# A change to a kernel

A Trainium2 kernel in raw Bass. Each change is traced through the code before it is run; then its result is given, and at the end why.

## The inputs

From the reference program:

~~~python
D_MODEL = 1024
BATCH = 1
SEQ = 1024
DEPTH = 1
N_MEM = 256
D_MIX = D_MODEL
RET_WIDTH = D_MIX // 2
RET_HEADS = 4
RET_HEAD_DIM = RET_WIDTH // RET_HEADS
POOL_WIDTH = D_MIX - RET_WIDTH
POOL_WINDOWS = (2, 4, 8, 16)
POOL_GROUP = POOL_WIDTH // len(POOL_WINDOWS)
IN_COLS = 4 * RET_WIDTH + POOL_WIDTH
CHUNK = 128
ROPE_BASE = 10000.0
XA_HEADS = 4
XA_HEAD_DIM = D_MODEL // XA_HEADS
D_FF = ((8 * D_MODEL // 3 + 255) // 256) * 256
CONV_WIDTH = 3
EPS = 1e-6
DEPTH_2 = 2
N_A_LAYERS = DEPTH_2 // 2
N_B_LAYERS = DEPTH_2 - N_A_LAYERS
HEAD_DIM = 128
GDN_HEADS = D_MODEL // HEAD_DIM
GDN_DK = HEAD_DIM
GDN_DV = HEAD_DIM
GDN_WIDTH = GDN_HEADS * HEAD_DIM
CONV_K = 4
CHUNK_2 = 64
FOX_HEADS = D_MODEL // HEAD_DIM
FOX_WIDTH = FOX_HEADS * HEAD_DIM
Q_BLOCK = 128
_drawn_inputs = setup_inputs
def setup_inputs(seed=0):
    out = dict(first_inputs(seed))
    for name, value in second_inputs(seed + 1).items():
        if name != "x":
            out[name + "_2"] = value
    return out
def setup_inputs(seed=0):
    import zlib
    import numpy as np
    out = dict(_drawn_inputs(seed))
    spreads = {}
    factors = {'ret_gn_g': 5.262,
     'xa_norm_g': 8.0,
     'mem_norm_g': 8.0,
     'ffn_norm_g': 3.037,
     'ffn_conv_b': 6.038,
     'kv_k_norm_2': 3.038,
     'fox_q_norm_2': 4.098}
    for name, (base, spread) in spreads.items():
        noise = np.random.default_rng([zlib.crc32(name.encode()), seed]).standard_normal(out[name].shape)
        drawn = base * np.exp(spread * noise) if base else spread * noise
        out[name] = __import__('jax').numpy.asarray(drawn.astype(out[name].dtype))
    for name, factor in factors.items():
        out[name] = (out[name] * factor).astype(out[name].dtype)
    return out
~~~

## The kernel

This version passes the check below. Parts that the changes do not touch are left out, as marked.

~~~python
import math
from contextlib import ExitStack
import numpy as np
import concourse.bass as bass
from concourse import mybir
F32 = mybir.dt.float32
F32R = mybir.dt.float32r
I32 = mybir.dt.int32
ALU = mybir.AluOpType
ACT = mybir.ActivationFunctionType
AX_X = mybir.AxisListType.X
P = 128
S = 1024
D = 1024
KT = D // P
HALF = 512
NB = S // P
EPS = 1e-6
N_MEM = 256
RET_HEADS, RET_DH = 4, 128
XA_HEADS, XA_DH = 4, 256
# ... lines 22 to 26 left out
GDN_HEADS, GDN_DK = 8, 128
FOX_HEADS, FOX_D = 8, 128
# ... lines 29 to 32 left out
T_RET = 0
# ... lines 34 to 41 left out
T_GDN = T_FF + 2 * PAIRS + 2 * FF_STEPS
T_GO = T_GDN + 4 * GDN_HEADS
T_FOX = T_GO + KT
T_FO = T_FOX + 4 * FOX_HEADS
FO_A = 3
# ... lines 47 to 57 left out
    at = {slab: i for i, slab in enumerate(order + [(m, KT - 1) for m in FINAL])}
# ... lines 59 to 69 left out
FO_TURN, FO_SLABS, FO_GROUPS = half_plan(FO_A)
FO_TILES = (len(FO_SLABS) + KT - 1) // KT
T_END = T_FO + FO_TILES
# ... lines 73 to 77 left out
EV_FOX = EV_GO + KT
EV_FO = EV_FOX + 4 * FOX_HEADS
# ... lines 80 to 92 left out
VEC_COLS = _n
# ... lines 94 to 108 left out
def shape_constants():
    i = np.arange(P)
    row, col = i[:, None], i[None, :]
# ... lines 112 to 122 left out
def build(nc, w_stream, x_t, mem_t, positions, vecs, rows, small_w, pool_w, consts, x_spill, c_rows, out):
    ctx = ExitStack()
    with ctx:
        def sb(name, shape, dt=F32):
            return ctx.enter_context(nc.sbuf_tensor(name, shape, dt))
        def sem(name):
            return ctx.enter_context(nc.semaphore(name))
        raw = [sb(f"w_raw{i}", [P, KT, P]) for i in range(2)]
        whi = [sb(f"w_hi{i}", [P, KT, P], F32R) for i in range(2)]
        wlo = [sb(f"w_lo{i}", [P, KT, P], F32R) for i in range(2)]
        const = sb("const", [P, CONST_COLS])
        vec = sb("vec", [P, VEC_COLS])
# ... lines 135 to 138 left out
        tiny = sb("tiny", [P, 16, 64])
        stat = sb("stat", [P, 32])
# ... lines 141 to 145 left out
        eps, unit_col = sb("eps", [P, 1]), sb("unit_col", [P, 1])
        both_g = sb("both_g", [P, KT])
        sum_w = sb("sum_w", [P, KT, 2])
        hhi = sb("h_hi", [P, KT, S], F32R)
        hlo = sb("h_lo", [P, KT, S], F32R)
# ... lines 151 to 159 left out
        H = sb("head", [P, 4, S])
        N = sb("norm", [P, 4, S])
        with nc.sbuf_tensor("yt", [P, KT, S], F32) as yt:
# ... lines 163 to 190 left out
        B_T, B_W = pool_flat[:, 0:SQ], pool_flat[:, SQ:2 * SQ]
# ... lines 192 to 208 left out
        POOL_U, POOL_B = [X[:, 5 * S + i * W_POOL:5 * S + (i + 1) * W_POOL] for i in range(2)]
        POOL_C, POOLED = Nf[:, 0:W_POOL], Nf[:, W_POOL:W_POOL + S]
        FP = S + 2
        gp = [ctx.enter_context(nc.psum_tensor(f"gemm{i}", [P, S], F32)) for i in range(2)]
        ps = [ctx.enter_context(nc.psum_tensor(f"small{i}", [P, S], F32)) for i in range(2)]
        pa, pb = ps[0][:, :], ps[1][:, :]
# ... lines 215 to 221 left out
        def ck(ap, n):
            return ap[:, n * P:(n + 1) * P]
        def over(ap, n):
            return ap.rearrange("p (a c) -> p a c", a=1).broadcast_to([P, n, P])
        ident, ones, triu = cn("ident"), cn("ones"), cn("triu")
        w_loaded = [sem(f"w_loaded{i}") for i in range(2)]
        vec_loaded, const_loaded = sem("vec_loaded"), sem("const_loaded")
# ... lines 229 to 231 left out
        w_gained, w_hi_done, w_split = sem("w_gained"), sem("w_hi_done"), sem("w_split")
        small_step, small_split = sem("small_step"), sem("small_split")
        eps_set = sem("eps_set")
        pe_slot = sem("pe_slot")
        tile_out, tile_added = sem("tile_out"), sem("tile_added")
        sq_ready, sq_added = sem("sq_ready"), sem("sq_added")
# ... lines 238 to 269 left out
        gd_kdec, v_turned, gd_vb = sem("gd_kdec"), sem("v_turned"), sem("gd_vb")
# ... lines 271 to 273 left out
        ch_ks, ch_r, ch_vn_mm, ch_vn, ch_s_mm, ch_s = (sem("ch_ks"), sem("ch_r"), sem("ch_vn_mm"), sem("ch_vn"),
# ... lines 275 to 277 left out
        share_mm, share_added = sem("share_mm"), sem("share_added")
# ... lines 279 to 283 left out
        RET, GDN, FOX = RET_HEADS, GDN_HEADS, FOX_HEADS
        NMIX, NMEM, NXA, NFF, NFIN, NGDN, NGP, NFOX, NFP = range(9)
# ... lines 286 to 288 left out
        HMIX, HRET, HMEM, HXA, HXO, HFF, HGDN, HGO, HFOX, HFO = range(10)
        Y_GDN, Y_FOX = RET, RET + GDN
        PLANES_ZERO = 32
        F_MM, F_OUT, F_E, F_READY = 2, 2, 2, 1
        C_MM, C_MOVED = 2, 16
# ... lines 294 to 300 stand in the diff
        POOL_AT = (36, 46, 60)
        SUM_PE = 4
# ... lines 303 to 309 stand in the diff
            late = 1 if w == XA_HEADS else 0
            return 1, 10 + late, 13 + late
        def xo_groups(s):
            for (a, first), (b, last) in zip(XO_STEPS, XO_STEPS[1:]):
                if a <= s <= b:
                    return first + (last - first) * (s - a) // (b - a)
# ... lines 316 to 327 left out
            return chain_at(w) + 3 * NB if w else 45
        def beside(w, s):
            return s + RISE.get(w, 0) % 3
# ... lines 331 to 337 stand in the diff
                    if (c == 1 and k == KT - 2 if f is None else k == KT - 1)]
        def rows_of(flat, h):
            return flat.rearrange("(h n) t -> h (n t)", n=NB)[h:h + 1].broadcast_to([P, S])
        def store_rows(engine, flat, src):
            return engine.dma_start(flat.rearrange("(h n) t -> n h t", n=NB), src)
# ... lines 343 to 348 stand in the diff
        def squares(j, k):
            if j == NMIX:
# ... lines 351 to 360 left out
        GDN_TILE = (1, 0, 2, 3)
# ... lines 362 to 365 left out
        def _(sp):
            sp.dma_start(raw[0][:, :, :], w_stream[0]).then_inc(w_loaded[0], 16)
            for k in range(KT):
                if k == 1:
                    sp.dma_start(raw[1][:, :, :], w_stream[1]).then_inc(w_loaded[1], 16)
                sp.dma_start(xres[:, k, :], x_t[k]).then_inc(x_loaded[k], 16)
            def load_pair(i):
                for t in range(2):
                    sp.wait_ge(w_split, 2 * i + t - 1)
                    sp.dma_start(raw[t][:, :, :], w_stream[2 * i + t]).then_inc(w_loaded[t], 16)
# ... lines 376 to 379 left out
            for n in range(T_FOX - T_GDN):
                t, src = T_GDN + n, T_GDN + n
                if t < T_GO:
                    src = T_GDN + n // 4 * 4 + GDN_TILE[n % 4]
                sp.wait_ge(w_split, t - 1)
                sp.dma_start(raw[t % 2][:, :, :], w_stream[src]).then_inc(w_loaded[t % 2], 16)
# ... lines 386 to 405 left out
                if n == 5 or (n % 4 == 2 and 0 < h < GDN):
# ... lines 407 to 412 left out
                    if h:
                        sp.wait_ge(ch_vn_mm, NB * h)
# ... lines 415 to 423 left out
            for n, runs in enumerate(FO_PIECES):
                t = T_FO + n
                sp.wait_ge(w_split, t - 1)
                for e, i, width in runs:
                    sp.dma_start(raw[t % 2][:, e:e + width, :],
                                 w_stream[T_FO + i // KT][:, i % KT:i % KT + width, :]).then_inc(w_loaded[t % 2], 16)
            for k in range(KT):
                sp.wait_ge(tile_added, 3 * KT + k + 1)
                sp.dma_start(out[k][:, half(0)], xres[:, k, half(0)]).then_inc(stored, 16)
        @block.gpsimd
# ... lines 434 to 440 stand in the diff
                nc.gpsimd.tensor_tensor(whi[d][:, :, :], raw[s][:, :, :], unit, ALU.mult).then_inc(w_hi_done, 1)
            def split_slot(t, s, turn, into=None, behind=False):
                d = s if into is None else into
                hi_slot(t, s, turn, d)
                pool.wait_ge(w_hi_done, t + 1)
                if behind:
                    pool.wait_ge(w_split, t)
                nc.gpsimd.tensor_tensor(wlo[d][:, :, :], raw[s][:, :, :], whi[d][:, :, :].bitcast(F32),
# ... lines 449 to 455 stand in the diff
                pool.dma_start(dst, src).then_inc(const_loaded, 16)
            pool.wait_ge(vec_loaded, 16)
            pool.wait_ge(const_loaded, 64)
            fcols = small_raw[:, :, N_AB:N_SMALL]
            gain = vec[:, VEC_AT["kv_g"]:VEC_AT["kv_g"] + KT].rearrange("p (k a) -> p k a", a=1)
            nc.gpsimd.tensor_tensor(fcols, fcols, gain.broadcast_to([P, KT, FOX]), ALU.mult).then_inc(small_step, 1)
            pool.wait_ge(small_step, 1)
            for c, width in ((0, N_AB), (N_AB, FOX)):
                nc.gpsimd.tensor_copy(small_hl[:, :, 2 * c:2 * c + width], small_raw[:, :, c:c + width]).then_inc(small_step, 1)
            pool.wait_ge(small_step, 3)
            for c, width in ((0, N_AB), (N_AB, FOX)):
                nc.gpsimd.tensor_tensor(small_hl[:, :, 2 * c + width:2 * (c + width)], small_raw[:, :, c:c + width],
                                        small_hl[:, :, 2 * c:2 * c + width].bitcast(F32), ALU.subtract).then_inc(small_split, 1)
            def split_pair(i):
                for s in range(2):
                    pool.wait_ge(pe_slot, 2 * i + s - 1)
                    split_slot(2 * i + s, s, i + 1)
# ... lines 473 to 495 left out
            pool.wait_ge(xa_probs, 2 * XA_HEADS - 1)
# ... lines 497 to 511 left out
            def fox_gain(i, j):
                t, s, name = T_FOX + j, j % 2, ("kv_g", "fox_g", "kv_g", "fox_g")[j]
                gain = vec[:, VEC_AT[name]:VEC_AT[name] + KT].rearrange("p (k a) -> p k a", a=1)
                pool.wait_ge(w_loaded[s], 32 * i + 16 * (t // 2 + 1))
                nc.gpsimd.tensor_tensor(raw[s][:, :, :], raw[s][:, :, :], gain.broadcast_to([P, KT, P]),
                                        ALU.mult).then_inc(w_gained, 1)
            def fox_split(i, j):
# ... lines 519 to 521 left out
                nc.gpsimd.tensor_tensor(whi[s][:, :, :], raw[s][:, :, :], unit, ALU.mult).then_inc(w_hi_done, 1)
                pool.wait_ge(w_hi_done, 4 * i + (t + 1))
                nc.gpsimd.tensor_tensor(wlo[s][:, :, :], raw[s][:, :, :], whi[s][:, :, :].bitcast(F32),
                                        ALU.subtract).then_inc(w_split, 1)
# ... lines 526 to 530 left out
            for k in range(KT):
                pool.wait_ge(h_hi_done, KT * HFOX + k + 1)
                nc.gpsimd.tensor_tensor(hlo[:, k, :], xres[:, k, :], hhi[:, k, :].bitcast(F32), ALU.subtract).then_inc(h_lo_done, 1)
# ... lines 534 to 548 left out
        def _(pe):
            mm = nc.tensor.matmul
            def dot3(dst, w_hi, w_lo, a_hi, a_lo, first, last):
                mm(dst, w_hi, a_hi, start=first, stop=False)
                mm(dst, w_hi, a_lo, start=False, stop=False)
                return mm(dst, w_lo, a_hi, start=False, stop=last)
            def gemm_tile(t, b, a_hi, a_lo, width, fresh=None, among=None, s0=0, held=None, frees=False):
                d = b if held is None else held
                pe.wait_ge(w_split, t + 1)
                for k in range(KT):
                    if fresh is not None:
                        pe.wait_ge(h_lo_done, KT * fresh + k + 1)
                    for c in range(0, width, HALF):
                        w = min(HALF, width)
                        last = dot3(gp[b][:, c:c + w], whi[d][:, k, :], wlo[d][:, k, :],
                                    a_hi[:, k, c:c + w], a_lo[:, k, c:c + w], k == 0, k == KT - 1)
                        if k == KT - 1 and c + w == width:
                            last.then_inc(pe_slot, 1)
                        elif frees and c + w == width:
# ... lines 568 to 576 stand in the diff
                        if b and second is not None:
                            pe.wait_ge(*second)
                    for c in range(2):
                        at = slice(c * HALF, (c + 1) * HALF)
                        d = held[b]
                        last = dot3(gp[b][:, at], whi[d][:, k, :], wlo[d][:, k, :], a_hi[:, k, at], a_lo[:, k, at],
                                    k == 0, k == KT - 1)
                        if k == KT - 1 and c:
                            last.then_inc(pe_slot, 1)
                        if among is not None:
                            among(n)
                        n += 1
            def early_group(t0, prod, i, n_k, out):
                m, k, c = i // (2 * n_k), i % (2 * n_k) // 2, i % 2 * HALF
                if k == c == 0:
                    pe.wait_ge(w_split, t0 + m + 1)
# ... lines 593 to 603 left out
            def part_groups(t0, prod, order, ev, lo, hi):
                for i in range(lo, hi):
                    slab, c = i // 2, i % 2 * HALF
                    (m, k), b = order[slab], slab // KT % 2
                    if c == 0:
                        if slab % KT == 0:
                            pe.wait_ge(w_split, t0 + slab // KT + 1)
# ... lines 611 to 617 left out
                    if c and k == KT - 2 and m < PART:
                        last.then_inc(share_mm, 1)
            def last_shares(t0, prod, ev, n):
                pe.wait_ge(w_split, t0 + KT)
                pe.wait_ge(h_lo_done, KT * (prod + 1))
                for f, m in enumerate(FINAL):
# ... lines 624 to 630 left out
                    last.then_inc(pe_slot if f == KT - 1 else share_mm, 1)
            def half_groups(lo, hi):
                for i in range(lo, hi):
# ... lines 634 to 636 left out
                    first = k == 0 or (f is not None and m < FO_A)
                    done = (k == KT - 2) if f is None else (k == KT - 1)
                    if fresh_tile:
                        pe.wait_ge(w_split, T_FO + slab // KT + 1)
                    if f is None:
                        b = m % 2
                        if first and c == 0:
                            pe.wait_ge(tile_out, EV_FO + m - 1)
                    else:
                        b = (FO_A + f) % 2
                        if first and f < 2:
                            pe.wait_ge(tile_out, EV_FO + FO_A + f - 1)
                        if c and first and f < 2:
                            pe.wait_ge(sq_added, SQ_FP + KT - 2)
                        elif first and f >= 2 and FO_TURN[f - 2] < FO_A:
                            pe.wait_ge(share_added, FO_ADDED + FO_A * c + FO_TURN[f - 2] + 1)
                        elif first and f >= 2:
                            pe.wait_ge(tile_out, EV_FO + FO_A + (KT - FO_A) * c + FO_TURN[f - 2] - FO_A + 1)
                    pe.wait_ge(h_lo_done, KT * HFO + (k + 1 if k < KT - 1 else KT + c))
                    head = mm(gp[b][:, at], whi[d][:, e, :], hhi[:, k, at], start=first, stop=False)
                    if fresh_tile and slab:
                        head.then_inc(pe_slot, 1)
                    mm(gp[b][:, at], whi[d][:, e, :], hlo[:, k, at], start=False, stop=False)
                    last = mm(gp[b][:, at], wlo[d][:, e, :], hhi[:, k, at], start=False, stop=done)
                    if i == len(FO_GROUPS) - 1:
                        last.then_inc(pe_slot, 1)
                    elif done and (f is not None or c == 1):
# ... lines 664 to 672 stand in the diff
                for n in range(4 * c, 4 * c + 4):
                    last = nc.tensor.transpose(ck(pa, n), R_TMP[:, n:n + 1].broadcast_to([P, P]), ident)
                last.then_inc(norm_wide, 1)
            def token_sums(dst, src):
                for n in range(NB):
                    last = mm(dst[:, n:n + 1], ck(src, n), ones[:, 0:1], start=True, stop=True)
# ... lines 679 to 683 left out
            def norm_sum(j, width=S):
                pe.wait_ge(sq_added, KT * (j + 1))
                src = N[:, 2, :] if j != NMEM else H[:, 1, 0:N_MEM]
# ... lines 687 to 736 left out
            def ret_among(w):
                def at(s):
                    if w == 0 and s == 36:
                        pe.wait_ge(const_loaded, 64)
                        pe.wait_ge(sq_added, KT * (NMIX + 1))
# ... lines 742 to 749 left out
                    if w == RET and s in POOL_AT:
                        pool_product(POOL_AT.index(s))
                return at
# ... lines 753 to 759 stand in the diff
                    gemm_tile(t, t % 2, hhi, hlo, S, None, among, 16 * j, W_LAUNCH if t == 2 else None, t == T_WOUT - 1)
            def pool_last(s):
                if s == 19:
                    pool_product(3)
            pe.wait_ge(tile_out, T_WOUT - 1)
            for i, (kind, m) in enumerate(MIX_OUT):
# ... lines 766 to 772 left out
                if i == 0:
                    gemm_pair(T_WOUT, hhi, hlo, HRET, pool_last, MIX_HELD[0:2], (tile_out, T_WOUT))
                elif i == 1:
# ... lines 776 to 811 left out
            def xa_among(w):
                def at(s):
                    if w == 0 and s == 14:
                        pe.wait_ge(sq_added, KT * (NXA + 1))
# ... lines 816 to 832 left out
            for w in range(XA_HEADS + 1):
                among = xa_among(w)
# ... lines 835 to 1070 left out
            for w in range(GDN + 1):
                among = gdn_among(w)
# ... lines 1073 to 1180 left out
            for w in range(FOX + 1):
                among = fox_among(w)
                if w == 0:
                    pe.wait_ge(tile_out, EV_FOX)
                    gemm_pair(T_FOX, hhi, hlo, HFOX, among)
                if w < FOX:
                    for j in range(0 if w else 2, 4):
                        t = T_FOX + 4 * w + j
                        pe.wait_ge(tile_out, EV_FOX + 4 * w + j - 1)
                        gemm_tile(t, t % 2, hhi, hlo, S, None, among, 16 * j, frees=t == T_FO - 1)
                else:
# ... lines 1192 to 1201 stand in the diff
            half_spread(1)
        @block.scalar
        def _(act):
# ... lines 1205 to 1211 left out
            def square(j, k, src):
                n = KT * j + k
                if n >= 2:
                    act.wait_ge(sq_added, n - 1)
                A(squares(j, k), src, ACT.Square).then_inc(sq_ready, 1)
            def root(j, width=S):
                act.wait_ge(norm_mm, j + 1)
                dst = N[:, 3, :] if j != NMEM else H[:, 1, N_MEM:2 * N_MEM]
                A(dst, pa[:, 0:width], ACT.Sqrt, bias=eps[:, 0:1], scale=1.0 / D).then_inc(norm_root, 1)
# ... lines 1221 to 1227 left out
            def evac(t, ev, dst, b, func=ACT.Copy, width=S):
                act.wait_ge(pe_slot, t + 1)
                A(dst, gp[b][:, 0:width], func).then_inc(tile_out, 1)
            def part_out(order, lo, hi, n):
                for m in parts_done(order, lo, hi):
                    act.wait_ge(share_mm, (PART + KT - 1) * n + m + 1)
                    A(yt[:, m, :], gp[m % 2][:, :], ACT.Copy).then_inc(tile_out, 1)
            def shares_out(ev, n, norm):
                for f, m in enumerate(FINAL):
                    if f < 2:
                        act.wait_ge(share_mm, (PART + KT - 1) * n + PART + f + 1)
                        A(yt[:, m, :], gp[m % 2][:, :], ACT.Copy).then_inc(tile_out, 1)
# ... lines 1240 to 1243 left out
            def half_square(m, c, f):
                n = SQ_FP + KT * c + f
                act.wait_ge(sq_added, n - 1)
                A(half_squares(c, f), yt[:, m, half(c)], ACT.Square).then_inc(sq_ready, 1)
            def half_out(lo, hi):
                for m, c, f in fo_units(lo, hi):
                    if f is None:
                        act.wait_ge(share_mm, FO_MM + m + 1)
                        A(yt[:, m, :], gp[m % 2][:, :], ACT.Copy).then_inc(tile_out, 1)
                        continue
                    if m < FO_A:
                        act.wait_ge(share_added, FO_ADDED + FO_A * c + m + 1)
# ... lines 1256 to 1263 stand in the diff
            def half_root(c):
                act.wait_ge(norm_mm, NFP + 1 + c)
                A(R_TMP[:, 4 * c:4 * c + 4], pa[:, c * HALF:c * HALF + 4], ACT.Sqrt, bias=eps[:, 0:1],
# ... lines 1267 to 1277 stand in the diff
            act.wait_ge(h_lo_done, KT * (HMIX + 1))
            act.wait_ge(sq_added, KT * (NMIX + 1))
            def ret_tile(h, j):
                t = T_RET + 4 * h + j
                if j < 2:
# ... lines 1283 to 1288 left out
                    A(dst, gp[t % 2][:, :], ACT.Copy)
                    A(SWAPPED[j][0:64, :], gp[t % 2][64:P, :], ACT.Copy)
                    A(SWAPPED[j][64:P, :], gp[t % 2][0:64, :], ACT.Copy).then_inc(tile_out, 1)
                elif j == 2:
# ... lines 1293 to 1312 left out
            for w in range(RET + 1):
                g, h = w - 1, w
                for s in range(65):
                    if h < RET and s in (16, 32, 48, 64):
                        ret_tile(h, s // 16 - 1)
                    if w == 0 and s == 36:
                        act.wait_ge(norm_mm, NMIX + 1)
                        A(R_H, pa[:, 0:NB], ACT.Sqrt, bias=eps[:, 0:1], scale=1.0 / D).then_inc(norm_root, 1)
# ... lines 1321 to 1681 left out
            for w in range(FOX + 1):
                g, h = w - 1, w
                for s in range(65):
                    if w == FOX - 1 and s in range(51, 64, 2):
                        hi_y((s - 51) // 2)
                    if w == 0 and s == 33:
# ... lines 1688 to 1691 left out
                        A(tiny[:, 0:2, :].rearrange("p a (n c) -> p n a c", n=NB),
                          pb[:, 0:2 * NB * FOX].rearrange("p (n a c) -> p n a c", n=NB, a=2), ACT.Copy).then_inc(gates_out, 1)
# ... lines 1694 to 1730 left out
                    if h < FOX and s == 49:
                        act.wait_ge(fx_rstd, 2 * h + 1)
                        A(R_QK, R_QK, ACT.Sqrt, bias=eps[:, 0:1], scale=1.0 / FOX_D).then_inc(fx_root, 1)
                    if h < FOX and s == 62:
# ... lines 1735 to 1745 left out
                                n = min(q + 1 - 4 * r, 4) * P
                                A(X4(5)[:, r * HALF:r * HALF + n], pb[:, 0:n], ACT.Copy).then_inc(fx_pt, 1)
                    if w == FOX:
# ... lines 1749 to 1757 stand in the diff
            half_out(fo_groups(64), len(FO_GROUPS))
            half_root(1)
            for k in range(KT):
# ... lines 1761 to 1764 left out
                act.dma_start(out[k][:, half(1)], xres[:, k, half(1)]).then_inc(stored, 16)
            act.wait_ge(stored, 2 * 16 * KT)
        @block.vector
        def _(dve):
# ... lines 1769 to 1775 left out
            def add_square(j, k, by=1):
                n = KT * j + k
                wide = j != NMEM
                ssq = H[:, 0, :] if j == NXA else N[:, 2, :] if wide else H[:, 1, 0:N_MEM]
                src = squares(j, k)
                dve.wait_ge(sq_ready, n + 1)
                if k == 0:
                    if j:
                        dve.wait_ge(norm_mm, j)
                    V.tensor_copy(ssq, src).then_inc(sq_added, 1)
                else:
                    dve.wait_ge(sq_added, n)
                    V.tensor_tensor(ssq, ssq, src, ALU.add).then_inc(sq_added, by)
# ... lines 1789 to 1793 left out
            def lo_part(p, k, src, dst_hi, dst_lo):
                dve.wait_ge(h_hi_done, KT * p + k + 1)
                V.tensor_tensor(dst_lo[:, k, :], src, dst_hi[:, k, :].bitcast(F32), ALU.subtract).then_inc(h_lo_done, 1)
            def norm_to_h(j, p, c, src, gain, dst_hi, dst_lo):
# ... lines 1798 to 1802 left out
                for k in range(KT):
                    if k >= 2:
                        dve.wait_ge(h_lo_done, KT * p + k - 1)
                    if gain is None:
                        V.tensor_tensor(t(k), src(k), r, ALU.mult).then_inc(norm_scaled, 1)
                    else:
                        V.scalar_tensor_tensor(t(k), src(k), vc(gain, k), r, ALU.mult, ALU.mult).then_inc(norm_scaled, 1)
# ... lines 1810 to 1901 left out
            def pool(j, win):
                W = W_POOL
                dve.wait_ge(tile_out, T_RET + 4 * RET + j + 1)
                src, dst, step = POOL_U, POOL_B, 1
                while step < win:
                    done(V.tensor_tensor(dst[:, PAD:], src[:, PAD:], src[:, PAD - step:W - step], ALU.add))
                    settle()
                    src, dst = dst, (POOL_C if dst is POOL_B else POOL_B)
# ... lines 1910 to 2218 left out
            def block_inverses(h):
# ... lines 2220 to 2240 left out
                for b in (4, 8):
                    n, cube, shape = BLK // (2 * b), b * b * b, [N_BLK, b, b, b]
                    part = B_W[:, 0:n * b * b].rearrange("p (a i j) -> p a i j", i=b, j=b)
# ... lines 2244 to 2275 left out
            def gdn_front(h, s):
# ... lines 2277 to 2284 left out
                if s == (beside(h, 27) if h else 38):
                    dve.wait_ge(rows_in, 16 * (h + 1))
                    for n in range(NB):
                        col = n * GDN + h
# ... lines 2289 to 2319 left out
            def gdn_back(g, w, s):
# ... lines 2321 to 2324 left out
                for l, b in enumerate(LEVELS):
                    at = level_at(w) + LEVEL_SLOTS * l
                    if s == at:
                        dve.wait_ge(inv_x_mm, NL * g + l + 1)
                        if l == NL - 1:
                            V.tensor_copy(XB[64:P, :], pa[64:P, 0:HALF]).then_inc(inv_x, 1)
                            continue
# ... lines 2332 to 2339 left out
                                        ALU.add).then_inc(inv_t, 1)
                if s == values_at(w):
                    dve.wait_ge(v_turned, g + 1)
# ... lines 2343 to 2348 stand in the diff
                at = chain_at(w)
# ... lines 2350 to 2365 stand in the diff
                            V.tensor_copy(state[:, :], pa[:, P:2 * P]).then_inc(ch_s, 1)
                        else:
                            dve.wait_ge(ch_s, u)
                            V.scalar_tensor_tensor(state[:, :], state[:, :], tiny[:, 8, col:col + 1], pa[:, P:2 * P], ALU.mult,
# ... lines 2370 to 2416 left out
            def add_shares(t0, ev, n, norm):
                for f, m in enumerate(FINAL):
                    if f >= 2:
                        if f < KT - 1:
                            dve.wait_ge(share_mm, (PART + KT - 1) * n + PART + f + 1)
# ... lines 2422 to 2452 left out
            def fox_gates():
# ... lines 2454 to 2464 left out
                V.scalar_tensor_tensor(tiny[:, 3, :], tiny[:, 2, :], -1.0, tiny[:, 2, :], ALU.mult, ALU.max).then_inc(gates_e, 1)
                dve.wait_ge(gates_e, F_E + 2)
                V.scalar_tensor_tensor(tiny[:, 11, :], tiny[:, 2, :], 0.0, tiny[:, 3, :], ALU.min, ALU.subtract).then_inc(gates_ready, 1)
# ... lines 2468 to 2480 left out
            def fox_max(g, q):
# ... lines 2482 to 2493 left out
                done(V.tensor_reduce(stat[:, 12 + z:13 + z], sc[:, 0:last + P], AX_X, ALU.max))
                settle()
                V.tensor_scalar(stat[:, 14 + z:15 + z], stat[:, 12 + z:13 + z], -1.0, None, ALU.mult).then_inc(fx_s, 1)
            def fox_rescale(g, q):
                z = 4 * (q % 2)
                dve.wait_ge(fx_exp, NB * g + q + 1)
                if q == 3:
                    V.reciprocal(stat[:, 15 + z:16 + z], stat[:, 15 + z:16 + z]).then_inc(fx_recip, 1)
                    return
                done(V.reciprocal(stat[:, 15 + z:16 + z], stat[:, 15 + z:16 + z]))
                settle()
                p = X4(3 + q % 2)[:, 0:(q + 1) * P]
                V.tensor_scalar(p, p, stat[:, 15 + z:16 + z], None, ALU.mult).then_inc(fx_p, 1)
            def fox_gate(g, f):
                cols = slice(f * HALF, (f + 1) * HALF)
# ... lines 2509 to 2515 stand in the diff
                    dve.wait_ge(norm_mm, NFP)
# ... lines 2517 to 2523 stand in the diff
                        continue
                    if m < FO_A:
                        dve.wait_ge(share_mm, FO_MM + FO_A + KT * c + f + 1)
# ... lines 2527 to 2533 stand in the diff
                V.reciprocal(R_TMP[:, 4 * c:4 * c + 4], R_TMP[:, 4 * c:4 * c + 4]).then_inc(norm_rstd, 1)
            def half_lo(c):
                dve.wait_ge(h_hi_done, KT * HFO + KT + c)
                V.tensor_tensor(hlo[:, KT - 1, half(c)], yt[:, KT - 1, half(c)], hhi[:, KT - 1, half(c)].bitcast(F32),
                                ALU.subtract).then_inc(h_lo_done, 1)
# ... lines 2539 to 2544 stand in the diff
                                       ALU.mult, ALU.mult).then_inc(post_scaled, 1)
            def half_x(c, k):
                dve.wait_ge(post_scaled, KT * (1 + c) + k + 1)
                V.tensor_tensor(xres[:, k, half(c)], xres[:, k, half(c)], pb[:, half(k % 2)], ALU.add).then_inc(tile_added, 1)
# ... lines 2549 to 2555 stand in the diff
                        fox_gates()
                    if w == 0 and s == 49:
                        fox_sums()
                    if h < FOX and s == 64:
# ... lines 2560 to 2564 left out
                        V.tensor_tensor(H[:, 2 + h % 2, :], gp[t % 2][:, :], WIDE_FOX, ALU.mult).then_inc(tile_out, 1)
# ... lines 2566 to 2572 left out
                    if h == FOX:
                        half_adds(fo_groups(s - 1), fo_groups(s))
                        if s in (24, 47):
# ... lines 2576 to 2586 stand in the diff
                            dve.wait_ge(fx_sq, 2 * h + j + 1)
                            if h:
                                dve.wait_ge(fx_wide, h)
# ... lines 2590 to 2608 left out
                    if s == 55:
                        k = H[:, h % 2, :]
                        dve.wait_ge(fx_wide, h + 1)
                        V.scalar_tensor_tensor(k, k, stat[:, 24:25], pa, ALU.mult, ALU.mult).then_inc(fx_qk, 1)
                    if s == 60:
                        fox_max(h, 0)
# ... lines 2615 to 2621 stand in the diff
                if k >= OUT_POOL:
                    half_x(1, k)
def kernel(**inputs):
# ... lines 2625 to 2629 left out
    def by_head(w, order):
        blocks = w.reshape(KT, P, KT, P)
        slabs = np.stack([blocks[k, :, m] for m, k in order + [(m, KT - 1) for m in FINAL]], 1)
# ... lines 2633 to 2652 left out
    vecs = {"mix_g": a["mix_norm_g"], "mem_g": a["mem_norm_g"], "xa_g": a["xa_norm_g"], "ffn_g": a["ffn_norm_g"],
# ... lines 2654 to 2681 left out
~~~

## The check

Each version is built for the chip and then run in the instruction-level simulator with its race detector on. The run must end, and the outputs must be finite and agree with the reference within bounds. A version can fail by a data race, a semaphore race, a deadlock, NaN or inf, wrong values, a read of memory that it has not written, or a refusal by the build. The simulator fills memory that was never written with NaN and refuses most reads of bytes that still belong to an earlier tile.

## Change 1, to the kernel above

~~~diff
--- before.py
+++ after.py
@@ -294,7 +294,7 @@
         MIX_HELD = [0, W_MIXED] + [i % 3 for i in range(2, len(MIX_OUT))]
         XO_EARLY = 2 * 2 * (KT - 2)
         XO_HIGH = [(XA_HEADS - 1, 21), (XA_HEADS - 1, 23), (XA_HEADS - 1, 25), (XA_HEADS - 1, 27), (XA_HEADS, 0), (XA_HEADS, 1)]
-        XO_LOW = XO_HIGH[0:4] + [(XA_HEADS, 5), (XA_HEADS, 6)]
+        XO_LOW = XO_HIGH[0:4] + [(XA_HEADS, 2), (XA_HEADS, 3)]
         XO_STEPS = ((0, 2), (1, 2), (11, 9), (14, 11), (17, 12), (27, 19), (30, 20), (31, XO_EARLY))
         N_GROUPS = 2 * KT * (KT - 1)
         OUT_POOL = 5
@@ -303,7 +303,7 @@
         SUM_GP = 2
         SQ_FIN, SQ_FOX, SQ_FP = KT * NFIN, KT * NFOX, KT * (NFP + 1)
         ACC = {0: H[:, 2, :], 1: H[:, 3, :]}
-        FO_FROM, FO_TO = 4, 67
+        FO_STEPS = ((0, 4), (26, 49), (50, 91), (67, len(FO_GROUPS)))
         GO_FROM, GO_TO = 1, 62
         RET_LAG = {1: 10}
         def xa_at(w):
@@ -331,7 +331,10 @@
         def key_turn_at(w):
             return chain_at(w) + 15 if w else 36
         def fo_groups(s):
-            return len(FO_GROUPS) * min(max(s - FO_FROM, 0), FO_TO - FO_FROM) // (FO_TO - FO_FROM)
+            for (a, first), (b, last) in zip(FO_STEPS, FO_STEPS[1:]):
+                if a <= s <= b:
+                    return first + (last - first) * (s - a) // (b - a)
+            return 0
         FO_MM, FO_ADDED = PART + KT - 1, PART
         def fo_units(lo, hi):
             return [(m, c, f) for _, m, k, c, f in FO_GROUPS[lo:hi]
@@ -343,6 +346,8 @@
         def half(c):
             return slice(c * HALF, (c + 1) * HALF)
         def half_squares(c, f):
+            if (c, f) == (1, KT - 1):
+                return N[:, 1, half(1)]
             return gp[f % 2][:, half(1 - c)] if c or f < KT - 2 else N[:, f % 2, half(c)]
         def parts_done(order, lo, hi):
             return [m for m in range(PART) if lo <= 2 * order.index((m, KT - 2)) + 1 < hi]
@@ -434,7 +439,6 @@
         def _(pool):
             nc.gpsimd.memset(unit_col[:, :], 1.0).then_inc(eps_set, 1)
             nc.gpsimd.memset(eps[:, :], EPS).then_inc(eps_set, 1)
-            pool.dma_start(vec[:, :], vecs).then_inc(vec_loaded, 16)
             unit = unit_col[:, 0:1].rearrange("p (a b) -> p a b", a=1).broadcast_to([P, KT, P])
             def hi_slot(t, s, turn, d):
                 pool.wait_ge(w_loaded[s], 16 * turn)
@@ -449,7 +453,9 @@
                                         ALU.subtract).then_inc(w_split, 1)
             pool.wait_ge(eps_set, 2)
             split_slot(0, 0, 1)
-            split_slot(1, 1, 1)
+            pool.wait_ge(w_hi_done, 2)
+            nc.gpsimd.tensor_tensor(wlo[1][:, :, :], raw[1][:, :, :], whi[1][:, :, :].bitcast(F32),
+                                    ALU.subtract).then_inc(w_split, 1)
             pool.dma_start(H[:, 3, :].bitcast(I32), positions.broadcast_to([P, S])).then_inc(pos_loaded, 16)
             for dst, src in ((const[:, :], consts), (row[:, :], rows.broadcast_to([P, N_SMALL])),
                              (small_raw[:, :, :], small_w), (poolw[:, :, :], pool_w)):
@@ -568,9 +574,10 @@
                             last.then_inc(h_free, 1)
                         if among is not None:
                             among(s0 + 2 * k + c // HALF)
-            def gemm_pair(t, a_hi, a_lo, fresh, among=None, held=(0, 1), second=None):
+            def gemm_pair(t, a_hi, a_lo, fresh, among=None, held=(0, 1), second=None, lead=1):
                 n = 0
-                for k, b in [(k, b) for k in range(KT - 2) for b in range(2)] + [(k, b) for b in range(2) for k in (KT - 2, KT - 1)]:
+                order = [(k, b) for b in range(2) for k in range(lead)] + [(k, b) for k in range(lead, KT - 2) for b in range(2)]
+                for k, b in order + [(k, b) for b in range(2) for k in (KT - 2, KT - 1)]:
                     pe.wait_ge(h_lo_done, KT * fresh + k + 1)
                     if k == 0:
                         pe.wait_ge(w_split, t + b + 1)
@@ -664,9 +671,14 @@
                         last.then_inc(share_mm, 1)
             def half_sums(c):
                 pe.wait_ge(sq_added, SQ_FP + KT * (c + 1))
-                for n in range(4 * c, 4 * c + 4):
-                    at = c * HALF + n % 4
-                    last = mm(pa[:, at:at + 1], ck(N[:, 2, :], n), ones[:, 0:1], start=True, stop=True)
+                parts = (N[:, 2, :], N[:, 1, :])[0:1 + c]
+                for i, part in enumerate(parts):
+                    if i:
+                        pe.wait_ge(sq_ready, SQ_FP + 2 * KT)
+                    for n in range(4 * c, 4 * c + 4):
+                        at = c * HALF + n % 4
+                        last = mm(pa[:, at:at + 1], ck(part, n), ones[:, 0:1], start=(i == 0 and n == 4 * c),
+                                  stop=(i == c and n == 4 * c + 3))
                 last.then_inc(norm_mm, 1)
             def half_spread(c):
                 pe.wait_ge(norm_rstd, S_FP + 1 + c)
@@ -753,7 +765,7 @@
             for w in range(RET + 1):
                 among = ret_among(w)
                 if w == 0:
-                    gemm_pair(T_RET, hhi, hlo, HMIX, among)
+                    gemm_pair(T_RET, hhi, hlo, HMIX, among, lead=2)
                 for j in range(0 if w else 2, 4):
                     t = T_RET + 4 * w + j
                     pe.wait_ge(tile_out, t - 1)
@@ -1192,10 +1204,10 @@
                     for s in range(64):
                         among(s)
                         half_groups(fo_groups(s - 1), fo_groups(s))
-                        if s == 48:
+                        if s == 51:
                             pe.wait_ge(fx_s, NB * FOX)
                             half_sums(0)
-                        if s == 51:
+                        if s == 54:
                             half_spread(0)
             half_groups(fo_groups(63), len(FO_GROUPS))
             half_sums(1)
@@ -1256,8 +1268,9 @@
                     else:
                         if (c, f) == (1, KT - 1):
                             act.wait_ge(pe_slot, T_END)
-                        else:
-                            act.wait_ge(share_mm, FO_MM + FO_A + KT * c + f + 1)
+                            A(half_squares(c, f), gp[(FO_A + f) % 2][:, half(c)], ACT.Square).then_inc(sq_ready, 1)
+                            continue
+                        act.wait_ge(share_mm, FO_MM + FO_A + KT * c + f + 1)
                         A(yt[:, m, half(c)], gp[(FO_A + f) % 2][:, half(c)], ACT.Copy).then_inc(tile_out, 1)
                         act.wait_ge(tile_out, EV_FO + FO_A + (KT - FO_A) * c + m - FO_A + 1)
                     half_square(m, c, f)
@@ -1267,11 +1280,17 @@
                   scale=1.0 / D).then_inc(norm_root, 1)
             def nt(k):
                 return N[:, k % 2, :]
+            act.dma_start(vec[:, :], vecs).then_inc(vec_loaded, 16)
             act.wait_ge(eps_set, 2)
+            A(stat[:, 28:29], eps[:, 0:1], ACT.Copy)
             act.wait_ge(vec_loaded, 16)
             for k in range(KT):
                 act.wait_ge(x_loaded[k], 16)
                 A(hhi[:, k, :], xres[:, k, :], ACT.Copy, scale=vc("mix_g", k)).then_inc(h_hi_done, 1)
+                if k == 1:
+                    act.wait_ge(w_loaded[1], 16)
+                    act.wait_ge(w_hi_done, 1)
+                    A(whi[1][:, :, :], raw[1][:, :, :], ACT.Copy).then_inc(w_hi_done, 1)
             for k in range(KT):
                 square(NMIX, k, xres[:, k, :])
             act.wait_ge(const_loaded, 64)
@@ -1749,9 +1768,9 @@
                         half_out(fo_groups(s - 1), fo_groups(s))
                         if s in (24, 47):
                             hi_half(s // 47)
-                        if s == 48:
+                        if s == 51:
                             half_root(0)
-                        if s == 49:
+                        if s == 52:
                             act.wait_ge(spilled, 2 * 16 * KT)
                             for k in range(KT):
                                 act.dma_start(xres[:, k, :], x_spill[k]).then_inc(x_loaded[k], 16)
@@ -2343,6 +2362,10 @@
                     dve.wait_ge(gd_kdec, g + 1)
                     V.tensor_tensor(chunks(N[:, 3, :]), chunks(pb), by_token(chunks(pb), by_head[:, g % 2, K_NORM, :]),
                                     ALU.mult).then_inc(gd_vb, 1)
+                    dve.wait_ge(gd_vb, g + 1)
+                    if g:
+                        dve.wait_ge(ch_vn_mm, NB * g)
+                    V.tensor_copy(rhs_r[:, :], ck(N[:, 3, :], 0)).then_inc(ch_r, 1)
                 if s == level_at(w) + (6 if w in (1, 2) else 4):
                     dve.wait_ge(gd_growth, g + 1)
                     V.tensor_tensor(N[:, 1, :], N[:, 1, :], yt[:, g, :], ALU.mult).then_inc(gd_qg, 1)
@@ -2350,16 +2373,11 @@
                 if s >= at and (s - at) // 3 < NB:
                     n = (s - at) // 3
                     u, col = NB * g + n, n * GDN + g
-                    if (s - at) % 3 == 0:
-                        if u:
-                            dve.wait_ge(ch_vn_mm, u)
-                        if n == 0:
-                            dve.wait_ge(gd_vb, g + 1)
-                            V.tensor_copy(rhs_r[:, :], ck(N[:, 3, :], 0)).then_inc(ch_r, 1)
-                        else:
-                            dve.wait_ge(ch_ks, (NB - 1) * g + n)
-                            V.scalar_tensor_tensor(rhs_r[:, :], pa[:, 0:P], tiny[:, 10, col:col + 1], ck(N[:, 3, :], n), ALU.mult,
-                                                   ALU.add).then_inc(ch_r, 1)
+                    if (s - at) % 3 == 0 and n:
+                        dve.wait_ge(ch_vn_mm, u)
+                        dve.wait_ge(ch_ks, (NB - 1) * g + n)
+                        V.scalar_tensor_tensor(rhs_r[:, :], pa[:, 0:P], tiny[:, 10, col:col + 1], ck(N[:, 3, :], n), ALU.mult,
+                                               ALU.add).then_inc(ch_r, 1)
                     if (s - at) % 3 == 2:
                         dve.wait_ge(ch_s_mm, u + 1)
                         if n == 0:
@@ -2509,7 +2527,7 @@
                 dve.wait_ge(fx_o, NB * g + 4 * f + 4)
                 dve.wait_ge(z_gate, Y_FOX + g + 1)
                 V.tensor_tensor(yt[:, g, cols], pb[:, HALF:S], H[:, 2 + g % 2, cols], ALU.mult).then_inc(fx_y, 1)
-            def half_add_square(c, f):
+            def half_add_square(c, f, by=1):
                 n, ssq, src = SQ_FP + KT * c + f, N[:, 2, half(c)], half_squares(c, f)
                 dve.wait_ge(sq_ready, n + 1)
                 if f == 0:
@@ -2517,7 +2535,7 @@
                     V.tensor_copy(ssq, src).then_inc(sq_added, 1)
                 else:
                     dve.wait_ge(sq_added, n)
-                    V.tensor_tensor(ssq, ssq, src, ALU.add).then_inc(sq_added, 1)
+                    V.tensor_tensor(ssq, ssq, src, ALU.add).then_inc(sq_added, by)
             def half_adds(lo, hi):
                 for m, c, f in fo_units(lo, hi):
                     if f is None:
@@ -2527,7 +2545,11 @@
                         dve.wait_ge(tile_out, EV_FO + m + 1)
                         V.tensor_tensor(yt[:, m, half(c)], yt[:, m, half(c)], gp[(FO_A + f) % 2][:, half(c)],
                                         ALU.add).then_inc(share_added, 1)
-                    if f:
+                    if (c, f) == (1, KT - 1):
+                        half_add_square(c, f - 1, 2)
+                        dve.wait_ge(pe_slot, T_END)
+                        V.tensor_copy(yt[:, m, half(c)], gp[(FO_A + f) % 2][:, half(c)]).then_inc(tile_out, 1)
+                    elif f:
                         half_add_square(c, f - 1)
             def half_rstd(c):
                 dve.wait_ge(norm_root, NFP + 1 + c)
@@ -2539,6 +2561,8 @@
             def half_scale(c, k):
                 if k == 0:
                     dve.wait_ge(norm_wide, W_FP + 1 + c)
+                    if c:
+                        dve.wait_ge(tile_out, EV_FO + FO_A + 2 * (KT - FO_A))
                 dve.wait_ge(x_loaded[k], 64)
                 dst = yt[:, k, half(c)] if c and k < OUT_POOL else pb[:, half(k % 2)]
                 V.scalar_tensor_tensor(dst, yt[:, k, half(c)], vc("fox_post_g", k), pa[:, half(c)],
@@ -2549,7 +2573,7 @@
             for w in range(FOX + 1):
                 g, h = w - 1, w
                 for s in range(65):
-                    for k, at in enumerate(((FOX - 1, 54), (FOX - 1, 56), (FOX - 1, 57), (FOX, 3), (FOX, 5), (FOX, 6), (FOX, 7))):
+                    for k, at in enumerate(((FOX - 1, 54), (FOX - 1, 56), (FOX - 1, 57), (FOX, 1), (FOX, 3), (FOX, 5), (FOX, 7))):
                         if (w, s) == at:
                             lo_part(HFO, k, yt[:, k, :], hhi, hlo)
                     if w == 0 and s == 41:
@@ -2576,11 +2600,11 @@
                             half_lo(s // 47)
                         if s == 47:
                             half_add_square(0, KT - 1)
-                        if s == 48:
+                        if s == 51:
                             half_rstd(0)
-                        if 52 <= s < 52 + KT:
-                            half_scale(0, s - 52)
-                            half_x(0, s - 52)
+                        if 55 <= s < 55 + KT:
+                            half_scale(0, s - 55)
+                            half_x(0, s - 55)
                         continue
                     for j in range(2):
                         if s == 4 * j + (43 if h else 45):
@@ -2615,7 +2639,6 @@
                     if s == 62:
                         fox_rescale(h, 0)
             half_adds(fo_groups(64), len(FO_GROUPS))
-            half_add_square(1, KT - 1)
             half_rstd(1)
             for k in range(KT):
                 half_scale(1, k)
~~~

### Trace

1. The hunks in order.
- XO_LOW: last two slots move to (4,2) and (4,3).
- FO_STEPS replaces the linear FO_FROM/FO_TO pacing of `fo_groups`.
- `half_squares(1,7)` becomes `N[:,1,half(1)]`.
- The `vec` DMA moves from Pool to ACT.
- The hi part of slab 1 moves to ACT (`whi[1]`, `w_hi_done`).
- `gemm_pair` gains `lead`; T_RET uses 2.
- `half_sums` gets a second part and new start/stop flags in `pa`.
- Half-0 sums, spread, root, reload and scale move three slots later.
- ACT squares unit (1,7) straight from PSUM; DVE copies it to `yt` and takes the `tile_out` increment.
- ACT writes `stat[:,28:29]`.
- The first `rhs_r` copy moves to `values_at`.
- `half_add_square` gets `by`; `half_scale(1,0)` gains a `tile_out` wait; `lo_part` slots shift; the closing `half_add_square(1, KT - 1)` goes.

2. XO_LOW. Slots (4,2) and (4,3) stay after the XO_HIGH slots (4,0) and (4,1) for the same k. The code that consumes the table is left out.

3. Pacing. `fo_groups(-1)` is 0 and `fo_groups(0)` is 4, so s=0 issues groups 0..3. Every later range starts where the last ended. The 128 groups split as 3·7·2 = 42 shared ones, then 3+5·8 = 43 per half, provided the hidden plan is half-major. Half 0 then ends at index 84. `fo_groups(46)` = 49+42·20//24 = 84 and `fo_groups(47)` = 85, so unit (0,7) falls at s=47, ahead of `half_add_square(0, KT - 1)` in that slot. One group later and DVE would block on itself; it fits exactly.

4. Do k=7 groups come before `half_lo`? `half_lo(0)` is at s=24, and `fo_groups(24)` = 4+41 = 45, so groups 42..44 are issued by then. A one-group first unit (m below 3) would make DVE wait at s=23 on work that needs its own s=24. The order is in left-out lines. The knots 49 = 42+7 and 91 = 85+6 match a first unit of eight groups, whose k=7 group is index 49, issued at s=27 (`fo_groups(27)` = 50). In half 1 that group is 92, at s=51 (`fo_groups(51)` = 93), after `half_lo(1)` at s=47. Nothing printed contradicts this reading.

5. Early groups and lo parts. If m=0 and m=1 alternate, k=1 starts at s=1 (group 4), k=3 at s=6 (group 12), k=4 at s=8 (group 16). DVE writes lo parts 3, 4, 5, 6 at s=1, 3, 5, 7, each in time. m=1 waits `tile_out, EV_FO`, which DVE supplies at (7,64), before window 8.

6. Moved half-0 tail. PE sums at 51 and spreads at 54; ACT roots at 51 and reloads x at 52; DVE does rstd at 51 and scale/add at 55..62, inside range(65). No earlier slot waits on a later one.

7. Startup. `pool.wait_ge(vec_loaded, 16)` stays and ACT issues the DMA. ACT waits `w_loaded[1]` ≥ 16 and `w_hi_done` ≥ 1, then increments to 2; Pool waits 2 before `wlo[1]`. That wait covers Pool's dropped `w_loaded[1]` wait, since ACT passed it first. Pool's next increment follows its wait for 2, so the two incrementers are ordered. SP reloads `raw[1]` only at `w_split` ≥ 2, after both readers. ACT already writes F32R in `hhi`, so the output type is legal, and lo subtracts the hi actually stored. `stat[:,28]` reads `eps` after `eps_set` ≥ 2; no printed line uses that column otherwise.

8. `gemm_pair`. lead=1 gives the old order. lead=2 gives (0,0),(1,0),(0,1),(1,1), then alternation from k=2. `start` stays at k==0 for each b, and n still runs 0..31.

9. `half_sums` flags. For c=0, n=0 carries start. By the Trainium skill's PSUM page, that clears the written bits of the 2 KiB bank over all four quadrants, so columns 1..3 overwrite without start. For c=1, columns 512..515 lie in the second bank: part 0 overwrites, part 1 accumulates. No printed matmul enters that bank between them. The sum is squares 0..6 plus square 7, as required.

10. Counts. DVE adds 1 six times, then 2 with (1,6), reaching `SQ_FP + 16`. ACT's sixteenth square gives `sq_ready` = SQ_FP+16, PE's second wait. `N[:,1,half(1)]` is written by that square first; (0,7) used `half(0)` of the row. DVE's `tile_out` follows `half_add_square(1, 6, 2)`, which waited for ACT's (1,6) square, hence for all ACT's earlier `tile_out` increments. Its total EV_FO+3+10 is what `half_scale(1,0)` waits for. No semaphore race.

11. Unit (1,7) itself. ACT reads `gp[0][:, half(1)]` after `pe_slot` ≥ T_END; DVE reads the same bank after the same wait. Does a line order them? None does: DVE's preceding add depends on square 6, not 7. The skill's PSUM page says two engines reading one bank and quadrant at once raise a collision on silicon. As memory accesses both are reads, to different destinations, so no byte depends on order and PE has finished writing the bank. Whether the simulator's detector counts read against read is not stated. This remains an open risk.

12. `rhs_r`. After `gd_vb` reaches g+1, DVE waits for it and, for g>0, for `ch_vn_mm` ≥ NB·g, the same value the old u = NB·g gave. The previous head's chain was issued in the preceding window, so no cycle forms. The n>0 branch keeps both its waits, and `ch_r` still gets one increment per chunk. Other users of `rhs_r` are not printed.

13. Weighing. Counts, waits and accumulation flags close. The riskiest new access is the double read of `gp[0][:, half(1)]`. Each reader is ordered after the writer by `wait_ge(pe_slot, T_END)`, but the readers are not ordered with each other; a detector that flags reads sharing a bank would report B. The hidden unit order is the lesser risk. As a race of bytes there is none, so the forecast is a pass, held with moderate confidence.

Verdict before the run: it passes the check (chance of passing: 63 in 100).

### Result

The version failed with a data race.

~~~text
PsumBankConflict: PSUM bank conflict (core 0): Activation READ(gemm0) and the earlier DVE READ(gemm0) both use PSUM bank 1, partitions 0-31, and nothing orders them: the earlier instruction is DVE instruction #1954 and engine Activation is only synchronized with DVE instructions through #1945.
Prior Instruction I-19677 : DVE TensorCopy wait:S[pe_slot]>=212 out=[dt.float32@yt_set+7680:[[8192, 128], [1, 512]]] in=[dt.float32@gemm0_set+512:[[1024, 128], [1, 512]]]  update:S[tile_out]++1
Current Instruction I-15463 : ACT Activation wait:S[pe_slot]>=212 out=[dt.float32@norm_set+1536:[[4096, 128], [1, 512]]] in=[dt.float32@gemm0_set+512:[[1024, 128], [1, 512]], 0, 1, 0] func=ActivationFunctionType.Square  update:S[sq_ready]++1
~~~

## Trying a fix

Step 11 found it: DVE's TensorCopy (#1954) and ACT's Square both read `gemm0` bank 1 after `pe_slot` 212, while ACT knows DVE only through #1945. DVE must wait for `sq_ready` at `SQ_FP + 2 * KT`; ACT's square needs nothing from that copy.

~~~diff
--- before.py
+++ after.py
@@ -2548,4 +2548,5 @@
                     if (c, f) == (1, KT - 1):
                         half_add_square(c, f - 1, 2)
+                        dve.wait_ge(sq_ready, SQ_FP + 2 * KT)
                         dve.wait_ge(pe_slot, T_END)
                         V.tensor_copy(yt[:, m, half(c)], gp[(FO_A + f) % 2][:, half(c)]).then_inc(tile_out, 1)
~~~

The sixteenth square of this norm raises `sq_ready` to `SQ_FP + 2 * KT`, so the DVE copy starts after ACT has finished reading the bank. ACT waits only for `pe_slot` there, and its later `half_root(1)` needs sums that do not depend on the copy, so no cycle forms. No count changes. The remaining risk is a fault in the short tail after this point, such as the new `half_sums(1)`; a pass is likely. Chance of passing: 90 in 100.

The patched version passed the check.

The run confirms that the added wait orders DVE's copy of `gemm0` bank 1 behind ACT's read; the patched version was not run on a chip. It cures the fault. The kept `dve.wait_ge(pe_slot, T_END)` is now redundant, since ACT's square already waited for that count. Only the overlap of the two reads of the bank is given up; both still read PSUM directly, as the change intended.

## Why change 1 failed

The rule that decides the case comes from the Trainium skill's PSUM page: two engines may not use one bank and quadrant at the same time, reads against reads included. Before the change ACT alone read this unit from PSUM: it copied the unit to `yt` and squared `yt`, so there was no second reader to order.

A chip would be exposed too: the page reports that ScalarE and VectorE reads that overlap raise `PSUM_COLLISION` and mostly return wrong data. This kernel was not run on a chip.

The trace in hindsight. The forecast was wrong at step 11. It found the exact pair, the bank and the missing order, then set them aside: "As memory accesses both are reads, to different destinations, so no byte depends on order", and "Whether the simulator's detector counts read against read is not stated." The second sentence is true of the check as printed. The PSUM page cited in that same step, however, includes reads against reads in the conflict, so an unordered pair on one bank should have been forecast as the likely failure. Step 13 repeated the error with "As a race of bytes there is none".

Step 10's count stands: ACT's sixteenth square gives `SQ_FP + 16`. In the printed lines of the failing version only PE waited for it; the patched version makes DVE wait for it as well.

Step 4's reading of the unit order still rests on knots, not on printed lines. The message does not test it directly, and the passing run agrees with it without proving it.

To carry over. When a change brings a second engine to a PSUM bank, check that its access is ordered with every other engine's access to the same bank and 32-partition quadrant, not only after the matmul. Two engines conflict there if their accesses overlap in time, even when both only read and whether or not they touch the same bytes.
